# A change to a kernel

A Trainium2 kernel in raw Bass. Each change is traced through the code before it is run; then its result is given, and at the end why.

## The inputs

From the reference program:

~~~python
D_MODEL = 2048
BATCH = 1
SEQ = 256
DEPTH = 1
DEC_BATCH = 8
DEC_SEQ = 1
PAST_LEN = 2048
PAGE_SIZE = 128
N_MEM = 256
CHUNK = 128
GMLP_GROUPS = 6
GMLP_GROUP_DIM = 128
GMLP_WIDTH = GMLP_GROUPS * GMLP_GROUP_DIM
POOL_WINDOWS = (2, 4, 8, 16)
POOL_GROUPS = len(POOL_WINDOWS)
POOL_GROUP_DIM = 192
POOL_WIDTH = POOL_GROUPS * POOL_GROUP_DIM
POOL_STATE = max(POOL_WINDOWS) - 1
XA_HEADS = 4
XA_HEAD_DIM = 128
XA_WIDTH = XA_HEADS * XA_HEAD_DIM
N_BRANCHES = 3
IN_WIDTH = 2 * GMLP_WIDTH + POOL_WIDTH + XA_WIDTH + N_BRANCHES * D_MODEL
SPLITS = (GMLP_WIDTH, 2 * GMLP_WIDTH, 2 * GMLP_WIDTH + POOL_WIDTH,
          2 * GMLP_WIDTH + POOL_WIDTH + XA_WIDTH)
N_EXPERT_GROUPS = 4
EXPERTS_PER_GROUP = 8
N_EXPERTS = N_EXPERT_GROUPS * EXPERTS_PER_GROUP
TOP_K = 2
D_EXPERT = 512
EPS = 1e-6
kernel_name = "hybrid_gmlp_pool_memxattn_hmoe_step"
_drawn_inputs = setup_inputs
def setup_inputs(seed: int = 0) -> dict:
    key = jax.random.key(seed)
    ks = iter(jax.random.split(key, 48))
    f32 = jnp.float32
    def nrm(shape, scale):
        return jax.random.normal(next(ks), shape, f32) * scale
    def gain(shape):
        return 1.0 + 0.05 * jax.random.normal(next(ks), shape, f32)
    G, E = N_EXPERT_GROUPS, EXPERTS_PER_GROUP
    return {
        "x_prompt": nrm((BATCH, SEQ, D_MODEL), 1.0),
        "x_sample": nrm((DEC_BATCH, DEC_SEQ, D_MODEL), 1.0),
        "mem_prompt": nrm((BATCH, N_MEM, D_MODEL), 1.0),
        "cache_mem_k": nrm((DEPTH, DEC_BATCH, N_MEM, XA_HEADS, XA_HEAD_DIM), 1.0),
        "cache_mem_v": nrm((DEPTH, DEC_BATCH, N_MEM, XA_HEADS, XA_HEAD_DIM), 1.0),
        "state_pool": nrm((DEPTH, DEC_BATCH, POOL_STATE, POOL_WIDTH), 1.0),
        "g_mix": gain((DEPTH, D_MODEL)),
        "w_in": nrm((DEPTH, D_MODEL, IN_WIDTH), D_MODEL ** -0.5),
        "ln_v_g": gain((DEPTH, GMLP_WIDTH)),
        "ln_v_b": nrm((DEPTH, GMLP_WIDTH), 0.02),
        "w_s": nrm((DEPTH, GMLP_GROUPS, CHUNK, CHUNK), CHUNK ** -0.5),
        "b_s": gain((DEPTH, GMLP_GROUPS, CHUNK)),
        "w_pool": nrm((DEPTH, POOL_GROUPS, POOL_GROUP_DIM, POOL_GROUP_DIM), POOL_GROUP_DIM ** -0.5),
        "pool_scale": gain((DEPTH, POOL_WIDTH)),
        "g_mem": gain((DEPTH, D_MODEL)),
        "w_mkv": nrm((DEPTH, D_MODEL, 2 * XA_WIDTH), D_MODEL ** -0.5),
        "w_br_a": nrm((DEPTH, GMLP_WIDTH, D_MODEL), GMLP_WIDTH ** -0.5),
        "w_br_b": nrm((DEPTH, POOL_WIDTH, D_MODEL), POOL_WIDTH ** -0.5),
        "w_br_c": nrm((DEPTH, XA_WIDTH, D_MODEL), XA_WIDTH ** -0.5),
        "w_o": nrm((DEPTH, D_MODEL, D_MODEL), D_MODEL ** -0.5),
        "g_ffn": gain((DEPTH, D_MODEL)),
        "w_rg": nrm((DEPTH, D_MODEL, G), D_MODEL ** -0.5),
        "b_rg": nrm((DEPTH, G), 0.01),
        "w_re": nrm((DEPTH, G, D_MODEL, E), D_MODEL ** -0.5),
        "b_re": nrm((DEPTH, G, E), 0.01),
        "w_gate": nrm((DEPTH, G, E, D_MODEL, D_EXPERT), D_MODEL ** -0.5),
        "w_up": nrm((DEPTH, G, E, D_MODEL, D_EXPERT), D_MODEL ** -0.5),
        "w_down": nrm((DEPTH, G, E, D_EXPERT, D_MODEL), D_EXPERT ** -0.5),
        "g_final": gain((D_MODEL,)),
    }
def setup_inputs(seed=0):
    import zlib
    import numpy as np
    out = dict(_drawn_inputs(seed))
    spreads = {}
    factors = {'ln_v_b': 2.935, 'b_re': 8.39}
    for name, (base, spread) in spreads.items():
        noise = np.random.default_rng([zlib.crc32(name.encode()), seed]).standard_normal(out[name].shape)
        drawn = base * np.exp(spread * noise) if base else spread * noise
        out[name] = __import__('jax').numpy.asarray(drawn.astype(out[name].dtype))
    for name, factor in factors.items():
        out[name] = (out[name] * factor).astype(out[name].dtype)
    return out
~~~

## The kernel

This version passes the check below. Parts that the changes do not touch are left out, as marked.

~~~python
import concourse.bass as bass
# ... lines 2 to 7 stand in the diff
AX = mybir.AxisListType
P = 128
D = 2048
KT = D // P
TP, TS = 256, 8
T = TP + TS
# ... lines 14 to 22 left out
NG, NE = 4, 8
NX = NG * NE
# ... lines 25 to 28 left out
EPR = 4
ROUNDS = NX // EPR
CHUNK = 4096
# ... lines 32 to 47 stand in the diff
def _span(count):
    global _n
    _n += count
    return _n - count
# ... lines 52 to 81 left out
def branch_kernel(nc, io, outs):
# ... lines 83 to 87 left out
    with ctx:
        def sb(name, n, dt=F32):
# ... lines 90 to 95 stand in the diff
        side = sb("side", 17456)
        ident = sb("ident", P)
        small = sb("small", 256)
        npass_i = sb("npass_i", 1, I32)
        bank = [ctx.enter_context(nc.psum_tensor(f"bank{i}", [P, 512], F32)) for i in range(8)]
        def view(t, at, *dims):
            n = 1
            for d in dims:
                n *= d
            v = t[:, at:at + n]
            if len(dims) == 1:
                return v
            names = "abc"[:len(dims)]
            pat = f"p ({' '.join(names)}) -> p {' '.join(names)}"
            return v.rearrange(pat, **dict(zip(names, dims)))
# ... lines 111 to 117 stand in the diff
        stB = view(trunk, 2 * KT * T + 1632, 6, 272)
        stN = view(trunk, 2 * KT * T, 768)
        sT = view(trunk, 2 * KT * T + 3264, 2, 32)
        Ps = view(trunk, 2 * KT * T + 3328, 256)
        PsT = view(trunk, 2 * KT * T + 3584, 2, 32)
        qn = view(trunk, 2 * KT * T + 3648, 512)
        at = 0
# ... lines 125 to 128 left out
        sg = side[:, 0:2 * 3 * T].rearrange(
            "p (b i t) -> p b i t", b=2, i=3)
        gp = view(side, 2 * 3 * T, 4, T)
# ... lines 132 to 134 left out
        at = 4096
# ... lines 136 to 163 left out
        at += 1024
# ... lines 165 to 170 stand in the diff
        hs = view(side, 2048, 512)
# ... lines 172 to 174 left out
        at = 12288
# ... lines 176 to 182 left out
        at += 384
# ... lines 184 to 195 stand in the diff
        sel = side[:, at:at + 96].rearrange("p (t g e) -> p t g e", t=3, g=NG)
# ... lines 197 to 214 left out
        thr2 = view(side, at, 9)
# ... lines 216 to 221 stand in the diff
        ys = view(trunk, 0, D)
        sq_out = view(trunk, 3 * D + KT * P, 512)
# ... lines 224 to 232 left out
        rs = view(small, 80, 2)
# ... lines 234 to 239 left out
        full = [sem(f"slot{i}_full") for i in range(6)]
        mem_in, x_in = [sem("mem0_in"), sem("mem1_in")], sem("x_in")
        gcol_in, const_in, ln_in, pool_in = sem("gcol_in"), sem("const_in"), sem("ln_in"), sem("pool_w_in")
        state_in, router_in, gfin_in = sem("state_in"), sem("router_in"), sem("gfin_in")
        cache_in = [sem("cache0_in"), sem("cache1_in")]
        kv_out, gv_out, st_out, y_out = sem("kv_out"), sem("gv_out"), sem("st_out"), sem("y_out")
        z_ready, z_done = sem("z_ready"), sem("z_done")
        aux_ready, aux_done = sem("aux_ready"), sem("aux_done")
        br_ready, merged = sem("br_ready"), sem("merged")
        id_ok, pool_chain, rc_ok = sem("id_ok"), sem("pool_chain"), sem("rc_ok")
        act_chain, dve_chain = sem("act_chain"), sem("dve_chain")
        mem_ss, mem_sqrt, x_ss, x_sqrt = sem("mem_ss"), sem("mem_sqrt"), sem("x_ss"), sem("x_sqrt")
        mem_var, x_var, ln_var, ln_sqrt = sem("mem_var"), sem("x_var"), sem("ln_var"), sem("ln_sqrt")
        xs_ready, ss_zero = sem("xs_ready"), sem("ss_zero")
        ln_done, negm_ready, exp_done = sem("ln_done"), sem("negm_ready"), sem("exp_done")
        ck_used, cv_used = sem("ck_used"), sem("cv_used")
        diff_ready, pad_ok = sem("diff_ready"), sem("pad_ok")
# ... lines 257 to 263 stand in the diff
        e_used, p_ready, p_step, silu_done, h_ready, y_ready = (
# ... lines 265 to 277 stand in the diff
        bra_v = w_br_a[0].rearrange("(j p) c -> p j c", p=P)
        brb_v = w_br_b[0].rearrange("(j p) c -> p j c", p=P)
        brc_v = w_br_c[0].rearrange("(j p) c -> p j c", p=P)
        wg_v = w_gate[0].rearrange("g e (p j) f -> p (g e) (j f)", j=KT)
        wu_v = w_up[0].rearrange("g e (p j) f -> p (g e) (j f)", j=KT)
# ... lines 283 to 303 stand in the diff
            for t in range(2):
                sp.dma_start(mem[:, t, :], mem_prompt[0, t * P:(t + 1) * P, :]).then_inc(mem_in[t], 16)
            sp.dma_start(slot(0), wmkv_v[:, :, 0:CC]).then_inc(full[0], 16)
# ... lines 307 to 338 stand in the diff
                else:
                    half, j = (c - 16) // 4, (c - 16) % 4
# ... lines 341 to 350 stand in the diff
            with sp.Fori(0, npass) as k:
                with sp.Fori(2, ROUNDS + 1) as r:
                    for c in range(ESLOTS, CPR + ESLOTS):
                        sp.wait_ge(e_used, k * (ROUNDS * CPR) + r * CPR + (c + 1 - 2 * CPR))
                        if c in (8, 16):
                            sp.sem_inc(sp_step, 1)
                        expert_load(c % CPR, bass.ds(r * EPR + EPR * (c // CPR - 2), EPR))
                for c in range(ESLOTS, CPR):
                    sp.wait_ge(e_used, k * (ROUNDS * CPR) + ((ROUNDS - 1) * CPR + c + 1))
                    expert_load(c, slice(NX - EPR, NX))
                with sp.If(k < npass - 1):
                    for c in range(ESLOTS):
                        sp.wait_ge(e_used, k * (ROUNDS * CPR) + (ROUNDS * CPR + c + 1))
                        expert_load(c, slice(0, EPR))
                sp.nop()
            for i in range(4):
                t, cols = i // 2, slice(i % 2 * 1024, (i % 2 + 1) * 1024)
# ... lines 368 to 373 left out
        def _(pool):
# ... lines 375 to 413 left out
            for i in range(2 * TS):
# ... lines 415 to 418 left out
                src = (cache_k if i < TS else cache_v)[0, i % TS].rearrange("(p m) h d -> p m (h d)", m=2)
                pool.dma_start(cache_flat[i % 2], src).then_inc(cache_in[i % 2], 16)
            pool.wait_ge(aux_done, A_PN + 2)
            pool.dma_start(new_st_p[0, 0], pn[0:NST, :]).then_inc(st_out, 16)
            pool.dma_start(new_st_s[0, :, NST - 1, :], pn[NST:NST + TS, :]).then_inc(st_out, 16)
            pool.wait_ge(st_out, 48)
            pool.wait_ge(kv_out, 64)
# ... lines 426 to 434 stand in the diff
                    pool.dma_start(wr[:, :, NG + g * NE:NG + (g + 1) * NE],
# ... lines 436 to 441 stand in the diff
            nc.gpsimd.iota(rev, pattern=[[-1, NE]], base=NE, channel_multiplier=0,
                           allow_small_or_imprecise_dtypes=True).then_inc(tri_ok, 1)
            nc.gpsimd.iota(thr, pattern=[[CAP, 9]], base=0, channel_multiplier=0,
                           allow_small_or_imprecise_dtypes=True).then_inc(tri_ok, 1)
            nc.gpsimd.memset(ones, 1.0).then_inc(pool_chain, 1)
            pool.wait_ge(pool_chain, 3)
            nc.gpsimd.affine_select(out=tri, in_=ones, compare_op=ALU.is_gt, fill=0.0, base=0,
                                    pattern=[[1, P]], channel_multiplier=-1).then_inc(tri_ok, 1)
# ... lines 450 to 453 left out
        def _(act):
# ... lines 455 to 459 left out
            def link(ins):
                chain[0] += 1
                ins.then_inc(act_chain, 1)
                act.wait_ge(act_chain, chain[0])
# ... lines 464 to 477 left out
            for n in range(Z_V):
                ps, c, t = take_z(n), n // 2, n % 2
                dst = (kvK if c < 2 else kvV)[:, t, (c % 2) * CC:(c % 2 + 1) * CC]
                nc.scalar.activation(dst, ps[:, 0:CC], ACT.Copy).then_inc(z_done, 1)
            for n in range(Z_V, Z_Q):
                nc.scalar.activation(vT[:, n - Z_V, :], take_z(n)[:, 0:T], ACT.Gelu).then_inc(z_done, 1)
            for n in range(Z_Q, Z_P):
                nc.scalar.activation(qT[:, n - Z_Q, :], take_z(n)[:, 0:T], ACT.Copy).then_inc(z_done, 1)
            act.wait_ge(ln_var, 1)
            nc.scalar.activation(lvar, lvar, ACT.Sqrt).then_inc(ln_sqrt, 1)
            for n in range(Z_P, Z_U):
                nc.scalar.activation(pT[:, n - Z_P, PAD:PAD + T], take_z(n)[:, 0:T], ACT.Copy).then_inc(z_done, 1)
            def quarter_squares(q):
                act.wait_ge(h_done, q + 1)
                for t, (_, n) in enumerate(TILES):
                    link(nc.scalar.activation(trunk[0:n, 0:512], x[0:n, t, 512 * q:512 * (q + 1)], ACT.Square,
                                              accum_out=ssh4[0:n, t, q:q + 1]))
            def exp_head(hd):
                act.wait_ge(negm_ready, hd + 1 + (hd > 1))
                if hd == 0:
                    act.wait_ge(kv_out, 64)
                ps = bank[2 + A_SC[hd] % AUX]
                for t in range(2):
                    ins = nc.scalar.activation(Pp[hd % 2][t],
                                               ps[:, t * NM:(t + 1) * NM], ACT.Exp, bias=negm[:, t:t + 1],
                                               scale=SCALE, accum_out=rs[:, t:t + 1])
# ... lines 504 to 509 stand in the diff
            exp_head(1)
            act.wait_ge(negm_ready, 3)
            nc.scalar.activation(Ps[0:32, :], bank[2 + A_SS % AUX][0:32, 0:256], ACT.Exp, bias=snegm[0:32],
                                 scale=SCALE, accum_out=srs[0:32]).then_inc(exp_done, 1)
            take_u(Z_U)
            take_u(Z_U + 1)
# ... lines 516 to 534 stand in the diff
                if b % 4 == 1 and b > 4:
# ... lines 536 to 544 left out
            for t, (_, n) in enumerate(TILES):
                nc.scalar.activation(xn2[0:n, t].rearrange("p j c -> p c j"), x[0:n, t, :].rearrange("p (c j) -> p c j", j=KT),
                                     ACT.Copy, scale=rh[0:n, t:t + 1]).then_inc(xn_copied, 1)
            act.wait_ge(np_ready, 1)
            npass = act.value_load(npass_i[0:1, 0:1], min_val=1, max_val=9)
            with act.Fori(0, npass) as k:
                with act.Fori(0, ROUNDS) as r:
                    it = k * ROUNDS + r
                    act.wait_ge(e_used, it * CPR + (CREDIT + 8))
                    nc.scalar.activation(hs, bank[0][:, :], ACT.Silu).then_inc(silu_done, 1)
                    for half in range(2):
                        act.wait_ge(e_used, it * CPR + (CREDIT + 20 + 4 * half))
                        for n in (2 * half, 2 * half + 1):
                            nc.scalar.activation(y[:, n, :], bank[2 + n][:, :], ACT.Copy).then_inc(y_ready, 1)
                        for n in (2 * half, 2 * half + 1):
# ... lines 560 to 566 stand in the diff
            nc.scalar.activation(rx, ssx, ACT.Sqrt).then_inc(f_sqrt, 1)
            act.wait_ge(f_rms, 1)
            nc.scalar.activation(ys[0:TS, :], x[0:TS, 2, :], ACT.Copy, scale=rx[0:TS, 2:3]).then_inc(ys_scaled, 1)
        @block.vector
        def _(dve):
            chain = [0]
            def link(ins):
                chain[0] += 1
                ins.then_inc(dve_chain, 1)
                dve.wait_ge(dve_chain, chain[0])
            def take(job):
                dve.wait_ge(aux_ready, job + 1)
                return bank[2 + job % AUX]
            V = nc.vector
# ... lines 581 to 586 stand in the diff
                V.tensor_scalar(ss, ss, 1.0 / n, EPS, ALU.mult, ALU.add).then_inc(done, 1)
            for t in range(2):
                dve.wait_ge(act_chain, t + 1)
                mean_eps(ssm[:, t:t + 1], D, mem_var)
# ... lines 591 to 703 left out
            def pool_group(g, src, other):
                w = WINDOWS[g]
                if g:
                    b0 = (1, 3, 4)[g - 1]
                    lo = w - 1
                    link(V.tensor_tensor(other[:, b0:, lo:272], src[:, b0:, lo:272], src[:, b0:, lo - w // 2:272 - w // 2],
                                         ALU.add))
                    src, other = other, src
# ... lines 712 to 747 left out
            link(V.tensor_tensor(m8, ps[:, 0:GG * TS].rearrange("p (g t) -> p g t", g=GG),
                                 bs[:, :, 0:1].to_broadcast([P, GG, TS]), ALU.add))
            V.tensor_tensor(brT[:, 0:GG, TP:T], brT[:, 0:GG, TP:T], m8, ALU.mult).then_inc(aux_done, 1)
            for k in range(GG):
                ps = take(A_PL + k)
# ... lines 753 to 760 stand in the diff
                        dve.wait_ge(merged, g * 2 + 3)
                    else:
# ... lines 763 to 780 stand in the diff
                V.tensor_tensor(x[:, 0:2, cols], x[:, 0:2, cols], ps[:, 0:2 * P].rearrange("p (t c) -> p t c", t=2),
                                ALU.add).then_inc(aux_done, 1)
# ... lines 783 to 789 left out
            link(V.tensor_reduce(ssh, ssh4, AX.X, ALU.add))
            V.tensor_scalar(ssh, ssh, 1.0 / D, EPS, ALU.mult, ALU.add).then_inc(h_var, 1)
            dve.wait_ge(h_sqrt, 1)
            V.reciprocal(rh, rh).then_inc(xn2_ready, 1)
            dve.wait_ge(lg_ready, KT)
# ... lines 795 to 801 stand in the diff
                                             in1=lgb[0:n, :], op0=ALU.mult, op1=ALU.add)
# ... lines 803 to 863 left out
            npass = dve.value_load(npass_i[0:1, 0:1], min_val=1, max_val=9)
            with dve.Fori(0, npass) as k:
                with dve.Fori(0, ROUNDS) as r:
                    it = k * ROUNDS + r
                    for q in range(4):
                        dve.wait_ge(aux_ready, it * JPR + (A_E + q + 1))
# ... lines 870 to 872 left out
                    dve.wait_ge(aux_ready, it * JPR + (A_E + 5))
                    V.tensor_copy(PwT, bank[6][:, 0:T]).then_inc(aux_done, 1)
                    slot_maps(bass.ds(r * EPR + EPR, EPR), it + k + 2)
                    dve.wait_ge(silu_done, it + 1)
                    dve.wait_ge(e_used, it * CPR + (CREDIT + 16))
                    V.tensor_tensor(h.rearrange("s j p -> s p j"), hs.rearrange("s (p j) -> s p j", j=4),
# ... lines 879 to 885 stand in the diff
                            dve.wait_ge(aux_ready, it * JPR + (A_E + q + 1))
                            xv = x[0:cnt, t, n * 512:(n + 1) * 512]
# ... lines 888 to 894 stand in the diff
            V.reciprocal(rx, rx).then_inc(f_rms, 1)
            dve.wait_ge(f_rms, 1)
            dve.wait_ge(gfin_in, 16)
            for t in range(2):
                for half in range(2):
                    cols = slice(half * 1024, (half + 1) * 1024)
# ... lines 901 to 903 left out
        def _(pe):
            mm, tr = nc.tensor.matmul, nc.tensor.transpose
# ... lines 906 to 909 left out
            def z(n):
                if n >= 2:
                    pe.wait_ge(z_done, n - 1)
                return bank[n % 2]
# ... lines 914 to 930 left out
            rows_to_columns(A_MEM, strided(0, P), P, lambda: pe.wait_ge(xs_ready, 1))
# ... lines 932 to 938 stand in the diff
                    for j in range(KT):
                        ins = mm(ps[:, 0:CC], memT[:, j, t * P:(t + 1) * P], w[:, j, :], start=j == 0, stop=j == KT - 1)
                    ins.then_inc(z_ready, 1)
                if c == 0:
                    rows_to_columns(A_X, strided(0, P), P, lambda: pe.wait_ge(xs_ready, 3))
                    rows_to_columns(A_X + 4, strided(1, P), P, lambda: pe.wait_ge(xs_ready, 4))
# ... lines 945 to 951 stand in the diff
                    for j in range(KT):
                        ins = mm(ps[:, 0:T], w[:, j, b * P:(b + 1) * P], xnT[:, j, :], start=j == 0, stop=j == KT - 1)
                    ins.then_inc(z_ready, 1)
# ... lines 955 to 1004 left out
            def sample_out(b):
                pe.wait_ge(cache_in[b % 2], 64 + 16 * (b // 2 + 1))
                for hd in range(NH):
                    for m in range(2):
                        ins = mm(bank[7][:, hd * TS + b:hd * TS + b + 1], cache[b % 2][:, m, hd * P:(hd + 1) * P],
                                 PsT[:, m, 4 * b + hd:4 * b + hd + 1], start=m == 0, stop=m == 1)
                ins.then_inc(cv_used if b < TS - 1 else sv_ready, 1)
# ... lines 1012 to 1068 left out
            sample_out(6)
            ps = aux(A_MX + 4)
            pe.wait_ge(dg_ready, 1)
# ... lines 1072 to 1077 stand in the diff
                ps = aux(A_PL + k)
                b0 = 3 * (k // 3)
                lo = ((b0, 0, P), (b0 + 1, 0, 64))
                hi = ((b0 + 1, 64, P), (b0 + 2, 0, P))
                parts = (((0, P, lo, 0),), ((0, 64, lo, P), (64, P, hi, 0)), ((0, P, hi, 64),))[k % 3]
                for o0, o1, ins_of, c0 in parts:
# ... lines 1084 to 1114 stand in the diff
                for t, (t0, cnt) in enumerate(TILES):
                    ins = tr(ps[0:cnt, t * P:(t + 1) * P], oT[:, b % 2, t0:t0 + cnt], ident[:, :])
                ins.then_inc(aux_ready, 1)
            def new_columns(b):
                ps = aux(A_R[b])
                pe.wait_ge(aux_done, A_O[b] + 1)
                for t, (t0, cnt) in enumerate(TILES):
                    ins = tr(ps[:, t0:t0 + cnt], x[0:cnt, t, b * P:(b + 1) * P], ident[0:cnt, 0:cnt])
                ins.then_inc(aux_ready, 1)
# ... lines 1124 to 1140 stand in the diff
                        new_columns(k - 2)
# ... lines 1142 to 1151 left out
            for t, (t0, cnt) in enumerate(TILES):
# ... lines 1153 to 1159 stand in the diff
                for u in range(last + 1):
                    lhs = tri if u == t else ones
                    ins = mm(ps[:, t * NX:(t + 1) * NX], lhs, self_[:, u, :], start=u == 0, stop=u == last)
# ... lines 1163 to 1165 left out
            npass = pe.value_load(npass_i[0:1, 0:1], min_val=1, max_val=9)
            with pe.Fori(0, npass) as k:
                with pe.Fori(0, ROUNDS) as r:
                    it = k * ROUNDS + r
                    def eaux(q):
                        pe.wait_ge(aux_done, it * JPR + (A_E + q - 1))
# ... lines 1172 to 1233 left out
    arrays, ins, outs = {}, [], []
# ... lines 1235 to 1243 left out
~~~

## The check

Each version is built for the chip and then run in the instruction-level simulator with its race detector on. The run must end, and the outputs must be finite and agree with the reference within bounds. A version can fail by a data race, a semaphore race, a deadlock, NaN or inf, wrong values, a read of memory that it has not written, or a refusal by the build. The simulator fills memory that was never written with NaN and refuses most reads of bytes that still belong to an earlier tile. The race detector takes semaphore waits and drains, with what follows from them, as order. Queue order serves between TensorE's matmuls and transposes, except in the row-tile case below; on another engine it does not order a compute instruction's write after an earlier compute instruction's read, whatever the distance. It also counts as data races, when nothing orders them, two engines on one PSUM bank and 32-partition quadrant, reads included; two matmuls from different row tiles of one tiling mode into one bank and quadrant; and two Pool instructions in which different Q7 cores both read or both write the same 16 partitions, the cores being counted from each operand's start partition. A wait on an engine's compute instruction covers its earlier compute instructions. Most reads of SBUF or PSUM bytes last written under another tensor's name are refused, padding included.

## Change 1, to the kernel above

~~~diff
--- before.py
+++ after.py
@@ -2,6 +2,7 @@
 from concourse import mybir
 from contextlib import ExitStack
 F32 = mybir.dt.float32
+F32R = mybir.dt.float32r
 I32 = mybir.dt.int32
 ALU = mybir.AluOpType
 ACT = mybir.ActivationFunctionType
@@ -32,16 +33,16 @@
 CC = CHUNK // KT
 FAR = 10000.0
 N_MKV, N_Z, N_GRP = 4, 11, 8
-GATE0 = N_MKV + N_Z
-OUT0 = GATE0 + 4 * N_GRP
-N_DENSE = OUT0 + 8
+N_EARLY = N_MKV + N_Z
+C_OUT = 4 * N_GRP
+PIECES = 2
 Z_COLS = (768, 1024, 1280, 2304, 2560, 1536, 1792, 2048, 0, 256, 512)
 GATE_COL = 2816
 Z_V, Z_Q, Z_P, Z_U, Z_G = 8, 14, 18, 24, 30
 Z_O = Z_G + 6 * N_GRP
 Z_END = Z_O + 16
 ESLOTS = 6
-EORDER = (4, 5, 3, 0, 1, 2)
+EORDER = (4, 5, 0, 1, 3, 2)
 CPR = 24
 CREDIT = ESLOTS
 _n = 0
@@ -90,6 +91,7 @@
             return ctx.enter_context(nc.sbuf_tensor(name, [P, n], dt))
         def sem(name):
             return ctx.enter_context(nc.semaphore(name))
+        arena = -(-nc.sbuf_base // 32) * 32
         ring = sb("ring", 4 * CHUNK)
         x_all = sb("x_all", 3 * D)
         trunk = sb("trunk", 3 * KT * T)
@@ -111,7 +113,6 @@
         x = view(x_all, 0, 3, D)
         xnT = view(trunk, 0, KT, T)
         brT = view(trunk, KT * T, KT, T)
-        mgT = view(trunk, 2 * KT * T, KT, T)
         memT = view(trunk, KT * T, KT, NM)
         mem = view(trunk, 2 * KT * T, 2, D)
         stA = view(trunk, 2 * KT * T, 6, 272)
@@ -165,6 +166,19 @@
         ext = side[:, at:at + 768].rearrange("p (k b t) -> p k b t", k=GG, b=TS)
         at += 768
         assert at <= 17456, at
+        def split_part(name, at, n):
+            return nc.alloc_sbuf_tensor_at(name, [P, n], F32R, offset=arena + 4 * at)
+        TRUNK0 = 4 * CHUNK + 3 * D
+        SIDE0 = TRUNK0 + 3 * KT * T
+        w_hi = [split_part(f"w_hi{b}", (3 - b) * CHUNK, KT * P).rearrange("p (j c) -> p j c", j=KT) for b in range(2)]
+        w_lo = [split_part(f"w_lo{b}", (3 - b) * CHUNK + KT * P, KT * P).rearrange("p (j c) -> p j c", j=KT)
+                for b in range(2)]
+        mg_hi_f = split_part("mg_hi", TRUNK0, KT * T)
+        mg_lo_f = split_part("mg_lo", TRUNK0 + KT * T, KT * T)
+        three = [mg_hi_f, mg_lo_f, split_part("xn_hi", TRUNK0 + 2 * KT * T, KT * T),
+                 split_part("br_hi", SIDE0 + 4096, KT * T), split_part("br_lo", SIDE0 + 4096 + KT * T, KT * T),
+                 split_part("xn_lo", SIDE0 + 4096 + 2 * KT * T, KT * T)]
+        mg_hi, mg_lo, xn_hi, br_hi, br_lo, xn_lo = [v.rearrange("p (j t) -> p j t", j=KT) for v in three]
         e_slot = {0: view(ring, 0, CHUNK), 1: view(ring, CHUNK, CHUNK), 2: view(ring, 2 * CHUNK, CHUNK),
                   3: view(ring, 3 * CHUNK, CHUNK), 4: view(side, 4096, CHUNK), 5: view(side, 8192, CHUNK)}
         y = view(side, 0, 4, 512)
@@ -184,12 +198,8 @@
         tri = view(side, at, P)
         ones = view(side, at + P, P)
         at += 2 * P
-        wr = view(side, at, KT, 36)
-        at += 576
         lg = view(side, at, 3, 36)
         at += 108
-        lgb = view(side, at, 36)
-        at += 36
         combx = view(side, at, 3, NX + EPR)
         comb = combx[:, :, 0:NX].rearrange("p t (g e) -> p t g e", g=NG)
         at += 108
@@ -216,6 +226,12 @@
         at += 9
         npf = view(side, at, 2)
         at += 2
+        assert at <= 4096 + 3 * KT * T
+        at = 4096 + 3 * KT * T
+        wr = view(side, at, KT, 36)
+        at += 576
+        lgb = view(side, at, 36)
+        at += 36
         assert at <= 17456, at
         xn2 = trunk[:, 0:3 * D].rearrange("p (t j c) -> p t j c", t=3, j=KT)
         xgT = view(trunk, 3 * D, KT, P)
@@ -257,7 +273,9 @@
         s_ready, dg_ready = sem("s_ready"), sem("dg_ready")
         merge_step = sem("merge_step")
         h_done, h_var, h_sqrt, xn2_ready = sem("h_done"), sem("h_var"), sem("h_sqrt"), sem("xn2_ready")
-        sv_ready, sv_done, lg_ready, e_free = sem("sv_ready"), sem("sv_done"), sem("lg_ready"), sem("e_free")
+        sv_ready, sv_done, lg_ready = sem("sv_ready"), sem("sv_done"), sem("lg_ready")
+        hi_done, lo_done, xh_done, xn_split, br_split = (
+            sem("hi_done"), sem("lo_done"), sem("xh_done"), sem("xn_split"), sem("br_split"))
         sp_step, gffnr_in, xn_copied = sem("sp_step"), sem("gffnr_in"), sem("xn_copied")
         lg_exp_in, lg_exp = sem("lg_exp_in"), sem("lg_exp")
         tri_ok, sel_ready, np_ready = sem("tri_ok"), sem("sel_ready"), sem("np_ready")
@@ -265,13 +283,16 @@
             sem("e_used"), sem("p_ready"), sem("p_step"), sem("silu_done"), sem("h_ready"), sem("y_ready"))
         sq_done, f_var, f_sqrt, f_rms = sem("sq_done"), sem("f_var"), sem("f_sqrt"), sem("f_rms")
         y_final, ys_scaled, ys_final = sem("y_final"), sem("ys_scaled"), sem("ys_final")
-        def dense_full(n):
-            total = 0
-            for k in range(n % 4, n + 1, 4):
-                total += 48 if GATE0 <= k < OUT0 and (k - GATE0) % 4 == 3 else 16
-            return total
-        before = {s: dense_full(max(n for n in range(N_DENSE) if n % 4 == s)) for s in range(4)}
-        before[4] = before[5] = 0
+        def early_full(n):
+            return 16 * (n // 4 + 1)
+        def raw_full(c, g=0):
+            base = early_full(N_EARLY - 3 + c % 2)
+            if c < 4:
+                return g * (64 if c % 2 else 32) + (base + (16, 16, 32, 64)[c])
+            k = c - C_OUT
+            return base + N_GRP * (64 if c % 2 else 32) + 16 * (k // 2 + 1)
+        before = {0: raw_full(C_OUT + 6), 1: raw_full(C_OUT + 7), 2: early_full(N_EARLY - 1), 3: early_full(N_EARLY - 4),
+                  4: 0, 5: 0}
         win_v = w_in[0].rearrange("(p j) c -> p j c", j=KT)
         wmkv_v = w_mkv[0].rearrange("(p j) c -> p j c", j=KT)
         wo_v = w_o[0].rearrange("(j p) c -> p j c", p=P)
@@ -283,21 +304,15 @@
         wd_v = w_down[0].rearrange("g e (p j) n -> p (g e) (j n)", j=4)
         def slot(n):
             return view(ring, (n % 4) * CHUNK, KT, CC)
-        def z_used(n):
-            if n < GATE0:
-                return 2 * (n + 1)
-            if n < OUT0:
-                return Z_G + 6 * ((n - GATE0) // 4) + 2 * ((n - GATE0) % 4 + 1)
-            return Z_O + 2 * (n - OUT0 + 1)
+        def slot_half(c, b):
+            return slot(c % 2)[:, :, b * P:(b + 1) * P]
         def gate_load(sp, g, i):
-            n = GATE0 + i
             src = win_v[:, :, bass.ds(g * CC + (GATE_COL + i * D), CC)]
-            sp.dma_start(slot(n), src).then_inc(full[n % 4], 16)
+            sp.dma_start(slot(i % 2), src).then_inc(full[i % 2], 16)
         def branch_load(sp, cols):
-            n = GATE0 + 3
-            sp.dma_start(slot(n)[:, 0:6, :], bra_v[:, :, cols]).then_inc(full[n % 4], 16)
-            sp.dma_start(slot(n)[:, 6:12, :], brb_v[:, :, cols]).then_inc(full[n % 4], 16)
-            sp.dma_start(slot(n)[:, 12:16, :], brc_v[:, :, cols]).then_inc(full[n % 4], 16)
+            sp.dma_start(slot(1)[:, 0:6, :], bra_v[:, :, cols]).then_inc(full[1], 16)
+            sp.dma_start(slot(1)[:, 6:12, :], brb_v[:, :, cols]).then_inc(full[1], 16)
+            sp.dma_start(slot(1)[:, 12:16, :], brc_v[:, :, cols]).then_inc(full[1], 16)
         block = ctx.enter_context(nc.Block())
         @block.sync
         def _(sp):
@@ -307,32 +322,32 @@
             sp.dma_start(x[:, 0, :], x_prompt[0, 0:P, :]).then_inc(x_in, 16)
             sp.dma_start(x[:, 1, :], x_prompt[0, P:TP, :]).then_inc(x_in, 16)
             sp.dma_start(x[0:TS, 2, :], x_sample[:, 0, :]).then_inc(x_in, 16)
-            for n in range(1, GATE0):
+            for n in range(1, N_EARLY):
                 if n >= 4:
-                    sp.wait_ge(z_ready, z_used(n - 4))
+                    sp.wait_ge(z_ready, 2 * (n - 3))
                 src = wmkv_v[:, :, n * CC:(n + 1) * CC] if n < N_MKV else \
                     win_v[:, :, Z_COLS[n - N_MKV]:Z_COLS[n - N_MKV] + CC]
                 sp.dma_start(slot(n), src).then_inc(full[n % 4], 16)
-            for i in range(4):
-                n = GATE0 + i
-                sp.wait_ge(z_ready, z_used(n - 4))
-                if i < 3:
-                    gate_load(sp, 0, i)
+            for i in range(2):
+                sp.wait_ge(z_ready, 2 * (N_EARLY - 3 + i + 1))
+                gate_load(sp, 0, i)
+            with sp.Fori(0, N_GRP - 1) as g:
+                for c in range(2, 6):
+                    sp.wait_ge(lo_done, g * (8 * PIECES) + 2 * PIECES * (c - 1))
+                    if c == 3:
+                        sp.sem_inc(sp_step, 1)
+                        branch_load(sp, bass.ds(g * CC, CC))
+                    else:
+                        gate_load(sp, g + c // 4, c % 4)
+            for c in range(C_OUT - 2, C_OUT + 8):
+                sp.wait_ge(lo_done, 2 * PIECES * (c - 1))
+                if c < C_OUT - 1:
+                    gate_load(sp, N_GRP - 1, 2)
+                elif c < C_OUT:
+                    branch_load(sp, slice(D - CC, D))
                 else:
-                    branch_load(sp, slice(0, CC))
-            with sp.Fori(0, N_GRP - 1) as g:
-                for i in range(3):
-                    sp.wait_ge(z_ready, g * 6 + (Z_G + 2 * (i + 1)))
-                    gate_load(sp, g + 1, i)
-                sp.wait_ge(br_ready, g * 2 + 2)
-                branch_load(sp, bass.ds(g * CC + CC, CC))
-            for c in range(8):
-                n = OUT0 + c
-                if c < 3 or c > 3:
-                    sp.wait_ge(z_ready, z_used(n - 4))
-                else:
-                    sp.wait_ge(br_ready, 2 * N_GRP)
-                sp.dma_start(slot(n), wo_v[:, :, c * CC:(c + 1) * CC]).then_inc(full[n % 4], 16)
+                    k = c - C_OUT
+                    sp.dma_start(slot(c % 2), wo_v[:, :, k * CC:(k + 1) * CC]).then_inc(full[c % 2], 16)
             def expert_load(c, e0):
                 if c < 16:
                     src = (wg_v if c < 8 else wu_v)[:, e0, (c % 8) * 1024:(c % 8 + 1) * 1024]
@@ -341,10 +356,10 @@
                     src = wd_v[:, e0, j * D + half * 1024:j * D + (half + 1) * 1024]
                 s = EORDER[c % ESLOTS]
                 sp.dma_start(e_slot[s].rearrange("p (e n) -> p e n", e=EPR), src).then_inc(full[s], 16)
-            sp.wait_ge(e_free, 1)
-            for c in range(ESLOTS):
-                if c >= 2:
-                    sp.wait_ge(z_ready, z_used(N_DENSE - 4 + c - 2))
+            for c, (signal, count) in enumerate(((br_ready, 2 * N_GRP), (br_ready, 2 * N_GRP),
+                                                 (lo_done, 2 * PIECES * (C_OUT + 7)), (lo_done, 2 * PIECES * (C_OUT + 8)),
+                                                 (z_ready, Z_END - 1), (z_ready, Z_END))):
+                sp.wait_ge(signal, count)
                 expert_load(c, slice(0, EPR))
             sp.wait_ge(np_ready, 1)
             npass = sp.value_load(npass_i[0:1, 0:1], min_val=1, max_val=9)
@@ -426,9 +441,6 @@
             pool.wait_ge(gv_out, 16)
             pool.wait_ge(aux_done, A_PL + 6)
             pool.wait_ge(sv_ready, 1)
-            nc.gpsimd.memset(comb, 0.0).then_inc(e_free, 1)
-            nc.gpsimd.memset(sel, 0.0).then_inc(tri_ok, 1)
-            nc.gpsimd.memset(lg, 0.0).then_inc(tri_ok, 1)
             with nc.allow_non_contiguous_dma(reason="router weights, d = (j p)"):
                 pool.dma_start(wr[:, :, 0:NG], w_rg[0].rearrange("(j p) g -> p j g", p=P)).then_inc(router_in, 16)
                 for g in range(NG):
@@ -436,6 +448,14 @@
                                    w_re[0, g].rearrange("(j p) e -> p j e", p=P)).then_inc(router_in, 16)
             pool.dma_start(lgb[:, 0:NG], row(b_rg[0], P)).then_inc(router_in, 16)
             pool.dma_start(lgb[:, NG:36], row(b_re[0].rearrange("g e -> (g e)"), P)).then_inc(router_in, 16)
+            pool.wait_ge(sv_done, 1)
+            nc.gpsimd.tensor_copy(br_hi, brT).then_inc(br_split, 1)
+            pool.wait_ge(br_split, 1)
+            nc.gpsimd.tensor_tensor(br_lo, brT, br_hi, ALU.subtract).then_inc(br_split, 1)
+            pool.wait_ge(br_ready, 2 * N_GRP)
+            nc.gpsimd.memset(comb, 0.0).then_inc(tri_ok, 1)
+            nc.gpsimd.memset(sel, 0.0).then_inc(tri_ok, 1)
+            nc.gpsimd.memset(lg, 0.0).then_inc(tri_ok, 1)
             pool.dma_start(gfin, row(g_final, P)).then_inc(gfin_in, 16)
             nc.gpsimd.iota(cidx, pattern=[[1, CAP]], base=0, channel_multiplier=0,
                            allow_small_or_imprecise_dtypes=True).then_inc(tri_ok, 1)
@@ -504,6 +524,13 @@
                     if t == 0:
                         link(ins)
                 ins.then_inc(exp_done, 1)
+            def split_hi(b, full_at, free=None):
+                act.wait_ge(full[full_at[0]], full_at[1])
+                if free:
+                    act.wait_ge(*free)
+                for p in range(PIECES):
+                    js = slice(p * KT // PIECES, (p + 1) * KT // PIECES)
+                    nc.scalar.activation(w_hi[b][:, js, :], slot_half(full_at[0], b)[:, js, :], ACT.Copy).then_inc(hi_done, 1)
             def take_u(n):
                 nc.scalar.activation(brT[:, n - Z_U, :], take_z(n)[:, 0:T], ACT.Gelu).then_inc(z_done, 1)
             exp_head(0)
@@ -516,19 +543,30 @@
             exp_head(2)
             exp_head(3)
             for n in range(Z_U + 2, Z_G):
+                if n == Z_G - 2:
+                    split_hi(0, (0, raw_full(0)))
                 take_u(n)
+            split_hi(1, (0, raw_full(0)))
+            act.wait_ge(sv_ready, 1)
+            act.wait_ge(diff_ready, 1)
+            for q in range(4):
+                nc.scalar.activation(xn_hi[:, 4 * q:4 * q + 4, :], xnT[:, 4 * q:4 * q + 4, :], ACT.Copy).then_inc(xh_done, 1)
             with act.Fori(0, N_GRP) as g:
-                for i in range(3):
-                    for b in range(2):
-                        n = 2 * i + b
-                        act.wait_ge(z_ready, g * 6 + (Z_G + n + 1))
-                        if i == 0:
-                            act.wait_ge(merged, g * 2 + (b + 1))
-                        nc.scalar.activation(sg[:, b, i, :], bank[n % 2][:, 0:T], ACT.Sigmoid).then_inc(z_done, 1)
+                for u in range(8):
+                    c = u // 2 + 1
+                    used = (z_ready, g * 6 + (Z_G + u + 1)) if u < 6 else (br_ready, g * 2 + (u - 5))
+                    split_hi(u % 2, (c % 2, raw_full(c, g) if c < 4 else raw_full(0, g + 1)), used)
+                    if u < 2:
+                        act.wait_ge(merged, g * 2 + (u + 1))
+                    if u < 6:
+                        nc.scalar.activation(sg[:, u % 2, u // 2, :], bank[u % 2][:, 0:T], ACT.Sigmoid).then_inc(z_done, 1)
             act.wait_ge(merged, 2 + 2 * N_GRP)
             for n in range(Z_O, Z_END):
                 ps = take_z(n)
                 b = n - Z_O
+                if b < 14:
+                    c = C_OUT + b // 2 + 1
+                    split_hi(b % 2, (c % 2, raw_full(c)))
                 if b >= 2:
                     act.wait_ge(aux_ready, A_O[b - 2] + 1)
                 nc.scalar.activation(oT[:, b % 2, :], ps[:, 0:T], ACT.Copy).then_inc(z_done, 1)
@@ -560,7 +598,7 @@
                             for t, (_, cnt) in enumerate(TILES):
                                 q = 3 * n + t
                                 act.wait_ge(aux_done, it * JPR + (A_E + 7 + q))
-                                act.wait_ge(sq_done, it * 12 + q)
+                                act.wait_ge(sq_done, it * 12 + (q + 1))
                                 nc.scalar.activation(sq_out[0:cnt, :], x[0:cnt, t, n * 512:(n + 1) * 512], ACT.Square,
                                                      accum_out=ssh4[0:cnt, t, n:n + 1]).then_inc(sq_done, 1)
             act.wait_ge(f_var, 1)
@@ -581,6 +619,7 @@
             nc.vector.memset(small[:, 60:68], 1.0).then_inc(ss_zero, 1)
             V.memset(pT[:, :, 0:PAD], 0.0).then_inc(pad_ok, 1)
             V.memset(ssh4, 1.0).then_inc(ss_zero, 1)
+            V.memset(rs, 1.0).then_inc(sq_done, 1)
             V.memset(rx, 1.0).then_inc(merged, 2)
             V.memset(rm, 1.0).then_inc(e_used, CREDIT)
             def mean_eps(ss, n, done):
@@ -753,8 +792,24 @@
                 V.tensor_scalar(brT[:, GG + k, :], ps[:, 0:T], pscale[:, k:k + 1], None, ALU.mult).then_inc(aux_done, 1)
             dve.wait_ge(sv_ready, 1)
             V.tensor_copy(brT[:, 12:16, TP:T], bank[7][:, 0:32].rearrange("p (h b) -> p h b", h=NH)).then_inc(sv_done, 1)
+            def split_lo(b, raw, hi):
+                for p in range(PIECES):
+                    js = slice(p * KT // PIECES, (p + 1) * KT // PIECES)
+                    dve.wait_ge(hi_done, hi + (p + 1))
+                    V.tensor_tensor(w_lo[b][:, js, :], slot_half(raw, b)[:, js, :], w_hi[b][:, js, :],
+                                    ALU.subtract).then_inc(lo_done, 1)
+            split_lo(0, 0, 0)
+            dve.wait_ge(st_out, 48)
+            for q in range(4):
+                dve.wait_ge(xh_done, q + 1)
+                V.tensor_tensor(xn_lo[:, 4 * q:4 * q + 4, :], xnT[:, 4 * q:4 * q + 4, :], xn_hi[:, 4 * q:4 * q + 4, :],
+                                ALU.subtract).then_inc(xn_split, 1)
+            split_lo(1, 0, PIECES)
             with dve.Fori(0, N_GRP) as g:
+                for u in range(2, 8):
+                    split_lo(u % 2, u // 2, g * (8 * PIECES) + PIECES * u)
                 for b in range(2):
+                    split_lo(b, 0, g * (8 * PIECES) + PIECES * (8 + b))
                     dve.wait_ge(z_done, g * 6 + (Z_G + 5 + b))
                     dve.wait_ge(br_ready, g * 2 + (b + 1))
                     if b == 1:
@@ -763,18 +818,27 @@
                         dve.wait_ge(merged, g * 2 + 2)
                     for i in range(3):
                         V.tensor_tensor(gp[:, i, :], sg[:, b, i, :], bank[2 + 3 * b + i][:, 0:T], ALU.mult).then_inc(merge_step, 1)
-                    dve.wait_ge(merge_step, g * 8 + (4 * b + 3))
+                    dve.wait_ge(merge_step, g * 12 + (6 * b + 3))
                     V.tensor_tensor(gp[:, 3, :], gp[:, 0, :], gp[:, 1, :], ALU.add).then_inc(merge_step, 1)
-                    dve.wait_ge(merge_step, g * 8 + (4 * b + 4))
-                    V.tensor_tensor(trunk[:, bass.ds(g * (2 * T) + (2 * KT * T + b * T), T)], gp[:, 3, :], gp[:, 2, :],
-                                    ALU.add).then_inc(merged, 1)
+                    dve.wait_ge(merge_step, g * 12 + (6 * b + 4))
+                    V.tensor_tensor(gp[:, 0, :], gp[:, 3, :], gp[:, 2, :], ALU.add).then_inc(merge_step, 1)
+                    dve.wait_ge(merge_step, g * 12 + (6 * b + 5))
+                    if b == 0:
+                        dve.wait_ge(br_split, 2)
+                    V.tensor_copy(mg_hi_f[:, bass.ds(g * (2 * T) + b * T, T)], gp[:, 0, :]).then_inc(merge_step, 1)
+                    dve.wait_ge(merge_step, g * 12 + (6 * b + 6))
+                    V.tensor_tensor(mg_lo_f[:, bass.ds(g * (2 * T) + b * T, T)], gp[:, 0, :],
+                                    mg_hi_f[:, bass.ds(g * (2 * T) + b * T, T)], ALU.subtract).then_inc(merged, 1)
             dve.wait_ge(gffnr_in, 16)
             def take_r(b):
                 ps = take(A_R[b])
                 if b >= 2:
                     dve.wait_ge(lg_ready, b - 1)
                 V.tensor_scalar(hgT[:, b % 2, :], ps[:, 0:T], gffnr[:, b:b + 1], None, ALU.mult).then_inc(aux_done, 1)
+            split_lo(0, (C_OUT + 1) % 2, PIECES * (2 * C_OUT + 2))
             for b in range(KT):
+                if b + 3 < KT:
+                    split_lo((b + 3) % 2, (C_OUT + (b + 3) // 2) % 2, PIECES * (2 * C_OUT + b + 3))
                 ps = take(A_O[b])
                 cols = slice(b * P, (b + 1) * P)
                 link(V.tensor_tensor(x[0:TS, 2, cols], x[0:TS, 2, cols], ps[0:TS, 2 * P:3 * P], ALU.add))
@@ -795,7 +859,7 @@
             V.tensor_copy(lgT[0:36, :], bank[7][0:36, 0:T]).then_inc(xn2_ready, 1)
             dve.wait_ge(xn2_ready, 1)
             dve.wait_ge(router_in, 16 * 7)
-            dve.wait_ge(tri_ok, 6)
+            dve.wait_ge(tri_ok, 7)
             ps = take(A_LT)
             for t, (_, n) in enumerate(TILES):
                 ins = V.scalar_tensor_tensor(out=lg[0:n, t, :], in0=ps[0:n, t * 36:(t + 1) * 36], scalar=rh[0:n, t:t + 1],
@@ -879,7 +943,7 @@
                                     bank[1][:, :].rearrange("s (p j) -> s p j", j=4), ALU.mult).then_inc(h_ready, 1)
                     dve.wait_ge(aux_ready, it * JPR + (A_E + 6))
                     V.tensor_copy(hT.rearrange("p j s -> p (j s)"), bank[7][:, :]).then_inc(aux_done, 1)
-                    dve.wait_ge(sq_done, it * 12)
+                    dve.wait_ge(sq_done, it * 12 + 1)
                     for n in range(4):
                         for t, (_, cnt) in enumerate(TILES):
                             q = 6 + 3 * n + t
@@ -888,7 +952,7 @@
                             V.tensor_tensor(xv, xv, bank[6 + q % 2][0:cnt, :], ALU.add).then_inc(aux_done, 1)
                 V.tensor_scalar(cidx, cidx, float(CAP), None, ALU.add).then_inc(p_step, 1)
                 dve.wait_ge(p_step, k * (ROUNDS + 1) + (ROUNDS + 2))
-            dve.wait_ge(sq_done, npass * (12 * ROUNDS))
+            dve.wait_ge(sq_done, npass * (12 * ROUNDS) + 1)
             link(V.tensor_reduce(ssx, ssh4, AX.X, ALU.add))
             mean_eps(ssx, D, f_var)
             dve.wait_ge(f_sqrt, 1)
@@ -932,7 +996,7 @@
             rows_to_columns(A_MEM + 4, strided(1, P), P, lambda: pe.wait_ge(xs_ready, 2))
             pe.wait_ge(aux_done, A_MEM + 8)
             for c in range(N_MKV):
-                pe.wait_ge(full[c % 4], dense_full(c))
+                pe.wait_ge(full[c % 4], early_full(c))
                 w = slot(c)
                 for t in range(2):
                     ps = z(2 * c + t)
@@ -945,7 +1009,7 @@
                     rows_to_columns(A_X + 8, strided(0, TS), TS, lambda: pe.wait_ge(xs_ready, 5))
             def project(c, between=None):
                 n = N_MKV + c
-                pe.wait_ge(full[n % 4], dense_full(n))
+                pe.wait_ge(full[n % 4], early_full(n))
                 w = slot(n)
                 for b in range(2):
                     ps = z(2 * n + b)
@@ -1072,6 +1136,7 @@
             for g in range(GG):
                 ins = mm(ps[:, g * TS:(g + 1) * TS], vN[0:TS, 2, g * P:(g + 1) * P], dg[0:TS, g, :], start=True, stop=True)
             ins.then_inc(aux_ready, 1)
+            sample_out(7)
             pe.wait_ge(diff_ready, 1)
             pe.wait_ge(pool_in, 128)
             for k in range(GG):
@@ -1084,31 +1149,34 @@
                     for i, (kb, p0, p1) in enumerate(ins_of):
                         ins = mm(ps[o0:o1, 0:T], wp[p0:p1, kb, c0:c0 + o1 - o0], diff[p0:p1, kb, :], start=i == 0, stop=i == 1)
                 ins.then_inc(aux_ready, 1)
-            sample_out(7)
             pe.wait_ge(aux_done, A_PL + 6)
             pe.wait_ge(sv_done, 1)
+            def three_products(ps, b, x_hi, x_lo, k0, k1, lo, rows=None):
+                for j in range(k0, k1):
+                    if j % (KT // PIECES) == 0:
+                        pe.wait_ge(lo_done, lo + (j * PIECES // KT + 1))
+                    if rows:
+                        rows(j)
+                    mm(ps[:, 0:T], w_hi[b][:, j, :], x_hi[:, j, :], start=j == k0, stop=False)
+                    mm(ps[:, 0:T], w_hi[b][:, j, :], x_lo[:, j, :], start=False, stop=False)
+                    ins = mm(ps[:, 0:T], w_lo[b][:, j, :], x_hi[:, j, :], start=False, stop=j == k1 - 1)
+                return ins
             with pe.Fori(0, N_GRP) as g:
-                for i in range(3):
-                    n = GATE0 + i
-                    pe.wait_ge(full[n % 4], g * 16 + dense_full(n))
-                    w = slot(n)
-                    for b in range(2):
-                        pe.wait_ge(z_done, g * 6 + (Z_G + 2 * i + b - 1))
-                        ps = bank[b]
-                        for j in range(KT):
-                            ins = mm(ps[:, 0:T], w[:, j, b * P:(b + 1) * P], xnT[:, j, :], start=j == 0, stop=j == KT - 1)
-                        ins.then_inc(z_ready, 1)
-                n = GATE0 + 3
-                pe.wait_ge(full[n % 4], g * 48 + dense_full(n))
-                w = slot(n)
+                for u in range(6):
+                    def x_parts(j):
+                        if u == 0 and j % 4 == 0:
+                            pe.wait_ge(xn_split, j // 4 + 1)
+                    pe.wait_ge(z_done, g * 6 + (Z_G + u - 1))
+                    three_products(bank[u % 2], u % 2, xn_hi, xn_lo, 0, KT, g * (8 * PIECES) + PIECES * u,
+                                   x_parts).then_inc(z_ready, 1)
+                pe.wait_ge(br_split, 2)
                 for b in range(2):
                     pe.wait_ge(merged, g * 2 + (b + 1))
                     for i, (k0, k1) in enumerate(((0, 6), (6, 12), (12, 16))):
-                        ps = bank[2 + 3 * b + i]
-                        for j in range(k0, k1):
-                            ins = mm(ps[:, 0:T], w[:, j, b * P:(b + 1) * P], brT[:, j, :], start=j == k0, stop=j == k1 - 1)
+                        ins = three_products(bank[2 + 3 * b + i], b, br_hi, br_lo, k0, k1,
+                                             g * (8 * PIECES) + PIECES * (6 + b))
                     ins.then_inc(br_ready, 1)
-            pe.wait_ge(merged, 2 + 2 * N_GRP)
+            pe.wait_ge(merged, 2 * N_GRP)
             def out_rows(b):
                 ps = aux(A_O[b])
                 pe.wait_ge(z_done, Z_O + b + 1)
@@ -1124,17 +1192,15 @@
             def logits(b):
                 pe.wait_ge(aux_done, A_R[b] + 1)
                 mm(bank[7][0:36, 0:T], wr[:, b, :], hgT[:, b % 2, :], start=b == 0, stop=b == KT - 1).then_inc(lg_ready, 1)
+            def last_merged(j):
+                if j >= KT - 2:
+                    pe.wait_ge(merged, 2 * N_GRP + j + 3 - KT)
             pe.wait_ge(router_in, 16 * 7)
             for c in range(8):
-                n = OUT0 + c
-                pe.wait_ge(full[n % 4], dense_full(n))
-                w = slot(n)
                 for b in range(2):
                     k = 2 * c + b
-                    ps = z(Z_O + k)
-                    for j in range(KT):
-                        ins = mm(ps[:, 0:T], w[:, j, b * P:(b + 1) * P], mgT[:, j, :], start=j == 0, stop=j == KT - 1)
-                    ins.then_inc(z_ready, 1)
+                    three_products(z(Z_O + k), b, mg_hi, mg_lo, 0, KT, PIECES * (2 * C_OUT + k),
+                                   last_merged if k == 0 else None).then_inc(z_ready, 1)
                     if k >= 1:
                         out_rows(k - 1)
                     if k >= 2:
@@ -1153,7 +1219,7 @@
                 ins = tr(ps[0:cnt, t * 36:(t + 1) * 36], lgT[0:36, t0:t0 + cnt], ident[0:36, 0:36])
             ins.then_inc(aux_ready, 1)
             pe.wait_ge(sel_ready, 4)
-            pe.wait_ge(tri_ok, 6)
+            pe.wait_ge(tri_ok, 7)
             ps = aux(A_POS)
             for t in range(4):
                 last = min(t, 2)
~~~

### Trace

1. Hunks in order.
 - Constants: F32R added; N_EARLY=15, C_OUT=32, PIECES=2; EORDER becomes (4,5,0,1,3,2).
 - `arena` recorded before `ring`; `mgT` removed.
 - `alloc_sbuf_tensor_at` aliases: w_hi/w_lo on ring slots 3 and 2; mg_hi, mg_lo, xn_hi on `trunk`; br_hi, br_lo, xn_lo on `side` from 4096.
 - `wr` and `lgb` move past 4096+3*KT*T.
 - Semaphores hi_done, lo_done, xh_done, xn_split and br_split are added; e_free is dropped. `raw_full` and `before` are new.
 - SP: gate, branch and output loads use slots 0 and 1 only, gated by lo_done.
 - Pool: br split; the three memsets move after br_ready.
 - ACT: split_hi. DVE: split_lo and a split merge result. PE: three_products, with sample_out(7) earlier.
 - sq_done gains one from `V.memset(rs, 1.0)`; tri_ok waits become 7.

2. Aliases. KT*T = 16*264 = 4224. The allocation order is ring (4*CHUNK), x_all (3*D), trunk, side, so TRUNK0 = 4*CHUNK+3*D is the first word of `trunk`. Hence mg_hi = trunk[0:4224], mg_lo = trunk[4224:8448] and xn_hi = trunk[8448:12672]. br_hi starts at side 4096 and xn_lo ends at 16768. wr and lgb end at 16768+576+36 = 17380, below 17456. Sizes close.

3. Raw loads. Slot 0 early loads are n=0,4,8,12, giving 64; raw_full(0)=80. Slot 1 likewise gives 64, raw_full(1)=80, and raw_full(3)=64+64=128, which matches 16 plus the branch's 48. Per group, slot 0 gains 32 and slot 1 gains 64. For g=7, raw_full(0,8)=64+16+256=336, equal to raw_full(32). Loads c=2..5 wait for lo_done g*16+4,8,12,16, the splits of load c-2. The tail c=30 waits for 116 = 7*16+4. Output loads 32..39 continue the same rule. Counts close.

4. Split buffers, first trip. ACT's split_hi(0) sits before take_u(28), after z_ready 28. Slot 3's last reader is n=11, finished at z_ready 24. split_hi(1) follows take_u(29), which needed z_ready 30, the last read of slot 2. In the loop, u=0 waits for z_ready 31, so product 0 has finished with w[0]. u=6 waits for br_ready g*2+1. DVE's split_lo waits for hi_done, which ACT raised after those waits, so w_lo is covered too. Middle trip g=3: hi_done base is 4+3*16=52, and DVE's u=2 waits for 48+4+1=53. This closes.

5. Does the group loop deadlock? PE product 2 needs lo index 2, made from ACT u=0, which needs product 0. Product 6 needs ACT u=4. DVE's b=0 split needs ACT u=6, which needs br_ready 2g+1. PE's b=0 branch needs merged 2g+1, already present from the initial 2 or the previous group. DVE's b=1 split needs br_ready 2g+2, and the PE asks only merged 2g+2. No cycle appears. Merge steps per b are three, one, one, one, which agrees with 12 per group and offsets 3, 4, 5, 6.

6. Does mg_hi overwrite live xnT? DVE waited for xh_done through 4, and its own xnT reads raise xn_split, on which the PE waits before the products that lead to br_ready. The mg_hi write follows that br_ready. mg_lo over brT is held by `dve.wait_ge(br_split, 2)`. xn_hi over PsT follows `act.wait_ge(sv_ready, 1)`, raised after sample_out(7). These close.

7. Pool. comb, sel and lg lie where the split tensors lay; their memsets wait for `br_ready, 2 * N_GRP`, after the last br and xn products. tri_ok: comb, sel, lg, cidx, rev, thr and tri make 7. Pool's br_lo waits for br_split 1 before reading br_hi. Copy and subtract on GpSimd with SBUF operands are legal engine work. sq_done now starts at 1, and the waits it*12+(q+1), it*12+1 and npass*96+1 agree.

8. Output phase, splits and waits. ACT iteration b splits for product b+2 after take_z(Z_O+b). DVE iteration b does split_lo for b+3, needing ACT b+1, hence product b+1. PE product b+1 comes before out_rows(b), so take(A_O[b]) is still served. For b=12 the last split is 15; ACT's last is b=13, product 15. No cycle in the printed lines.

9. Who else touches trunk[0:4224] in this phase? Formerly mgT was at 2*KT*T and the front held dead xnT. Now every output product reads `mg_hi[:, j, :]` for j from 0. The printed `quarter_squares` writes `trunk[0:n, 0:512]` as the Square output, and the diff does not alter it. Those words are mg_hi's j=0 whole and j=1 up to column 247. Is it run while mg_hi is live? In the output loop the guard is `if b % 4 == 1 and b > 4:`, so b=5, 9 and 13. The guarded line is left out, but quarter_squares(q) waits for `h_done, q + 1`, and this guard gives it three quarters at b=5, 9, 13, with products up to 15 still to come.

10. Order at b=5. ACT has waited for z_ready Z_O+6, so product 5 is complete. `h_done, 1` comes from DVE's early x additions (b about 3), and aux_ready for A_O[3] was raised by out_rows(3), before product 5. None says anything about product 6. Product 6 needs z_done Z_O+5, raised by ACT at b=4, and its reads of mg_hi j=0 and j=1 can run while ACT is in b=5. ACT's Square write is therefore unordered with product 6's reads. z_done of b=5 comes from the copy to oT ahead of the guard, so product 7 is not ordered after the squares either. That is a data race between ACT writes and PE reads of the same SBUF bytes. The Trainium skill says engines run in parallel and synchronise only by semaphores.

11. Consequences beyond the race. Product 8 waits for z_done of b=6, issued after the linked squares, so it is ordered after them and reads words last written under `trunk` through the name mg_hi. That would be a refused read, and on hardware wrong merged columns. It comes later than the conflict with product 6.

12. Ranking. The weight pipeline, counters, space and Pool moves close. The stale scratch target in quarter_squares is the fault, since mg_hi moved under it. The unordered write at b=5 against product 6's reads of trunk words 0..511 is met first; the foreign-name read (G) is second, and wrong values third. The forecast is a data race.

Verdict before the run: it fails with a data race (chance of passing: 5 in 100).

### Result

The version failed with a data race.

~~~text
RaceCondition: Single-core race (core 0)
WRITE(trunk) without proper synchronization with prior op READ(mg_hi_53) which is PE instruction #4143, but this WRITE is only synchronized with PE instructions through #4133.
Prior Instruction I-3777 :  PE Matmult out=[dt.float32@bank0_set:[[512, 128], [1, 264]]] in=[dt.float32r@mg_hi_53_set:[[4224, 128], [1, 264]], dt.float32r@w_lo0_51_set:[[2048, 128], [1, 128]]] start_tensor_calc=False stop_tensor_calc=False tile_size=(128, 128) tile_position=(0, 0) 
Current Instruction I-822 : ACT Activation wait:S[h_done]>=1 out=[dt.float32@trunk_set:[[12672, 128], [1, 512]], dt.float32@small_set+244:[[256, 128], [1, 1]]] in=[dt.float32@x_all_set:[[6144, 128], [1, 512]], 0, 1, 0] func=ActivationFunctionType.Square  update:S[act_chain]++1
~~~

## Trying a fix

Step 10 found it: the ACT Square with `h_done`>=1 is `quarter_squares(0)`, and PE #4143, reading mg_hi and w_lo0, fits product 6. The scratch needs dead words until product 15. `trunk` from 2*KT*T, formerly mgT, now holds xn_hi, finished before `merged, 2 + 2 * N_GRP`.

~~~diff
--- before.py
+++ after.py
@@ -511,5 +511,5 @@
                 act.wait_ge(h_done, q + 1)
                 for t, (_, n) in enumerate(TILES):
-                    link(nc.scalar.activation(trunk[0:n, 0:512], x[0:n, t, 512 * q:512 * (q + 1)], ACT.Square,
+                    link(nc.scalar.activation(trunk[0:n, 2 * KT * T:2 * KT * T + 512], x[0:n, t, 512 * q:512 * (q + 1)], ACT.Square,
                                               accum_out=ssh4[0:n, t, q:q + 1]))
             def exp_head(hd):
~~~

Words 8448 to 8959 are xn_hi's. Its last PE reads precede the final br_ready, which precedes the merge that ACT awaits before the output loop. Later `sq_out` overlaps only as ACT output, after linked squares. No count or space total changes. The remaining risk is a second fault in the expert phase, where left-out lines read `trunk` or `side` bytes last written under a split tensor's name. Chance of passing: 77 in 100.

The patched version passed the check.

The run confirms that moving the scratch clears the reported race and that no later fault stopped the simulated run, so the forecast's expert-phase risk did not show; the patched version was not run on a chip. The patch cures the fault: the squares no longer touch `mg_hi`, and no wait is added. It gives up no overlap and no part of the change. No other printed place needs the same mend. That no left-out line uses words 8448 to 8959 while the squares run cannot be read from the printed code; the simulated pass is the evidence for it.

## Why change 1 failed

The deciding rule comes from the message: a write must be synchronised with the earlier read. The Trainium skill's overview also calls unsynchronised shared access a real hazard.

Before the change, the scratch words held `xnT`, whose last readers had finished before ACT's `merged` wait, while `mgT` lay at 2*KT*T.

A chip would be harmed (not run): product 8 waits for `z_done` of b=6, issued after the squares, so it reads overwritten words.

The trace in hindsight. The forecast was right. Steps 9 and 10 decided it, and the message bears them out. Step 1 is too broad in saying that the gate loads are gated by `lo_done`, since the first two wait for `z_ready`. It also calls `before` new, though the diff replaces an earlier table of that name. Step 9 inferred the guarded call from the printed guard, since its body is left out, and step 10's "(b about 3)" for `h_done` is likewise inferred; the message supports the first quarter's wait. Step 11's second fault, product 8 reading words written under `trunk`, follows from the same line and is absent in the patched version.

To carry over. When a change gives a live buffer a new place inside a reused region, check every unchanged write into those words, scratch outputs such as a `Square` kept only for its accumulator included, against the new lifetime.
